# Two-layer encoder with rotary, bucket-biased and latent attention plus squared-ReLU MLPs

A Trainium2 kernel in Tile, and a series of changes to it. Each change is traced through the code, then its result is given.

The kernel runs a 256-token encoder of width 1024 through two layers, each with attention and a squared-ReLU MLP. Every weight chunk is loaded into one of three `raw` buffers and split by `split_piece` into F32R tiles `whi` and `wlo`, so that `mm3` forms a product from three matmuls on TensorE. ScalarE makes most of the rounded copies and the activations, VectorE the subtractions, ropes and maxima, and GpSimd the tables and inverse roots. The prologue of layer 0 is written in a fixed order inside `tc.manual_schedule()`, and generators such as `qk_b` feed projection steps into it and into the attention loop. Tiles of one tag share a fixed number of slots, and the semaphores are derived from the reads and writes in code order, besides the dependencies that `hold` adds by hand.

## The inputs

The reference program's inputs, by name, type and shape:

~~~text
x: float32 [1, 256, 1024]
norm_mix_g: float32 [2, 1024]
norm_mlp_g: float32 [2, 1024]
ab_w_in: float32 [1, 1024, 2304]
a_q_norm_g: float32 [1, 64]
a_k_norm_g: float32 [1, 64]
ab_w_out: float32 [1, 1024, 1024]
rel_bias: float32 [32, 8]
c_w_down: float32 [1, 1024, 416]
c_q_norm_g: float32 [1, 256]
c_kv_norm_g: float32 [1, 128]
c_w_uq: float32 [1, 256, 1536]
c_w_ukv: float32 [1, 128, 2048]
c_w_out: float32 [1, 1024, 1024]
mlp_w1: float32 [2, 1024, 4096]
mlp_w2: float32 [2, 4096, 1024]
final_norm_g: float32 [1024]
~~~

## The kernel

This version passes the check below. Parts that the changes do not touch are left out, as marked.

~~~python
import math
from contextlib import ExitStack
from itertools import chain
import numpy as np
import concourse.bass as bass
import concourse.tile as tile
from concourse import mybir
from concourse._compat import with_exitstack
F32 = mybir.dt.float32
F32R = mybir.dt.float32r
BF16 = mybir.dt.bfloat16
AF = mybir.ActivationFunctionType
OP = mybir.AluOpType
AX = mybir.AxisListType
PSUM = bass.MemoryType.PSUM
DRAM = bass.MemoryType.DRAM
P = 128
D = 1024
S = 256
NT = S // P
KT = D // P
GRID_W = 64
EPS = 1e-6
NEG = -1e30
HA = 8
HB = 8
HC = 16
DFF = 4096
CW = 2048
BRANCHES = ((128, 1), (512, 4), (2048, 16))
NUM_BUCKETS = 32
REL_MAX_DISTANCE = 1024
G_MIX, G_MLP, G_CQ, G_CKV = 0, 16, 32, 34
N_G = 36
R_AQ, R_AK, R_FIN = 0, 64, 128
N_R = 128 + D
K_COSA, K_SINA, K_CS, K_KR, K_ID, K_FLIP = 0, 128, 256, 512, 768, 896
N_K = 1024
def shape_constants():
    f = np.float32
    def inv_freq(dim):
        return np.power(f(10000.0), -np.arange(0, dim, 2, dtype=f) / f(dim), dtype=f)
    row = np.repeat(np.arange(S // GRID_W, dtype=f), GRID_W)
    col = np.tile(np.arange(GRID_W, dtype=f), S // GRID_W)
# ... lines 45 to 77 left out
    oh[NUM_BUCKETS, len(d):] = NEG
    return c, oh
def weight_chunks():
    order = [("qA", 0), ("qA", 1), ("kvA", 0)]
    order += [("qkB", i) for i in range(4)] + [("vB", 0), ("vB", 1)]
    order += [("outA", i) for i in range(4)]
    for l in range(2):
        if l == 1:
            order += [("down", 0), ("down", 1), ("uq", 0), ("uq", 1), ("ukv", 0)]
            order += [("outC", i) for i in range(4)]
        for u in range(17):
            if u < 16:
                order.append((f"w1_{l}", u))
            if u > 0:
                order.append((f"w2_{l}", u - 1))
    return order
RAW_BUFS, W_BUFS, LEAD = 3, 8, 4
N_SPIN = 12
SHARE_AB = (0, 2, 1, 0, 0, 1, 2, 2)
SHARE_C = (1, 1, 2, 1, 1, 2) + (1,) * 10
SIDE_STEPS = (1, 1, 2, 1, 1, 1, 1, 1, 1)
ORDER = weight_chunks()
N_CH = len(ORDER)
def pack_weights(ab_w_in, ab_w_out, c_w_down, c_w_uq, c_w_ukv, c_w_out, mlp_w1, mlp_w2):
    win, wout = ab_w_in[0], ab_w_out[0]
    def kmajor(w):
        r, c = w.shape
        return w.reshape(r // P, P, c).transpose(1, 0, 2).reshape(P, -1)
    perm = np.concatenate([np.arange(64) + 64 * h for j in range(4) for h in (j, j + 4)])
    qa = win[:, :512][:, perm]
    kva, qb, kb, vb = win[:, 512:768], win[:, 768:1280], win[:, 1280:1792], win[:, 1792:2304]
    wout = np.concatenate([wout[:512][perm], wout[512:]], 0)
    kr = c_w_down[0][:, 384:]
    krs = np.concatenate([kr[:, 16:], kr[:, :16]], 1)
    down = np.concatenate([c_w_down[0][:, :384], krs, krs, kr, kr], 1)
# ... lines 113 to 116 left out
    for i, (name, j) in enumerate(ORDER):
# ... lines 118 to 121 left out
        elif name == "qkB":
            half, which = divmod(j, 2)
            a = kmajor((qb, kb)[which][:, 256 * half:256 * half + 256])
        elif name == "vB":
            a = kmajor(vb[512 * j:512 * j + 512])
        elif name in ("outA", "outC"):
            w = wout if name == "outA" else c_w_out[0]
            kh, c = divmod(j, 2)
            a = kmajor(w[512 * kh:512 * kh + 512, 512 * c:512 * c + 512])
# ... lines 131 to 136 left out
        elif name.startswith("w1"):
            a = kmajor(mlp_w1[int(name[3])][:, 256 * j:256 * j + 256])
        else:
            a = kmajor(mlp_w2[int(name[3])][256 * j:256 * j + 256])
        out[i] = a
    return out
@with_exitstack
def encoder(ctx: ExitStack, tc: tile.TileContext, x, xg, wall, grow, const, onehot, relb, out):
    nc = tc.nc
    cp = ctx.enter_context(tc.tile_pool(name="cp", bufs=1))
    wp = ctx.enter_context(tc.tile_pool(name="wp", bufs=1))
    ap = ctx.enter_context(tc.tile_pool(name="ap", bufs=1))
    sp = ctx.enter_context(tc.tile_pool(name="sp", bufs=4))
    ps = ctx.enter_context(tc.tile_pool(name="ps", bufs=1, space=PSUM))
    dp = ctx.enter_context(tc.tile_pool(name="dp", bufs=1, space=DRAM))
    def psum(tag, bufs):
        return ps.tile([P, 512], F32, name=tag, tag=tag, bufs=bufs)
    def mm_bank():
        return psum("mm", 4)
    def s_bank():
        return psum("s", 2)
    def t_bank():
        return psum("o", 2)
    def o_bank():
        return psum("o", 2)
    def small(n, bufs=4):
        return sp.tile([P, n], F32, name=f"sm{n}", tag=f"sm{n}", bufs=bufs)
    def work():
        return sp.tile([P, 512], F32, name="work", tag="work", bufs=5)
    def halves(z):
        return z.rearrange("p (m t) -> p m t", m=2)
    raws, parts, done = {}, {}, set()
    at = {"take": 0, "piece": 0, "quarter": 0}
    def load(i, pieces=1):
        if i >= N_CH:
            return
        raws[i] = wp.tile([P, CW], F32, name="raw", tag="raw", bufs=RAW_BUFS)
        for q in range(pieces):
            s = slice(q * CW // pieces, (q + 1) * CW // pieces)
            nc.sync.dma_start(raws[i][:, s], wall[i, :, s])
    def split_piece(cast=nc.scalar.copy):
        i, q = divmod(at["piece"], 4)
        n = 2 if i >= 5 else 1
        at["piece"] += n
        if q % 2 == 0:
            parts[i, q // 2] = [wp.tile([P, CW // 2], F32R, name=z, tag=z, bufs=W_BUFS) for z in ("whi", "wlo")]
        hi, lo = parts[i, q // 2]
        raw = raws[i][:, 512 * q:512 * (q + n)]
        s = slice(512 * (q % 2), 512 * (q % 2 + n))
        cast = cast(hi[:, s], raw)
        nc.vector.tensor_tensor(lo[:, s], raw, hi[:, s].bitcast(F32), op=OP.subtract)
        if q + n == 4:
            load(i + RAW_BUFS)
        return cast
    def pump(n=2):
        for _ in range(n):
            p = at["piece"]
            if p >= 4 * N_CH or p >= at["quarter"] + LEAD:
                return
            if p % 4 == 0 and p // 4 >= 4 and p // 4 - 4 not in done:
                return
            split_piece()
    def quarter(n=2):
        at["quarter"] += 1
        pump(n)
    def take(name, j, n, whole=True):
        i = at["take"]
        assert ORDER[i] == (name, j), (ORDER[i], name, j)
        at["take"] += 1
        while whole and at["piece"] < 4 * i + 4:
            split_piece()
        def operand(k, c=slice(None)):
            half, kk = divmod(k, n // 2)
            return tuple(z.rearrange("p (k c) -> p k c", k=n // 2)[:, kk, c] for z in parts[i, half])
        return i, operand
    ALL = slice(None)
    def cols(i, n=P):
        return slice(i * n, i * n + n)
    def mm3(out, a, b, first, last):
        (ah, al), (bh, bl) = a, b
        nc.tensor.matmul(out, ah, bh, start=first, stop=False)
        nc.tensor.matmul(out, ah, bl, start=False, stop=False)
        return nc.tensor.matmul(out, al, bh, start=False, stop=last)
    def pair(z, *idx):
        return z[0][idx], z[1][idx]
    def tok(z, k, t):
        return pair(z, ALL, k, cols(t))
    g = cp.tile([P, N_G], F32, name="g")
    xgt = ap.tile([P, N_G + KT * S], F32, name="xgt", tag="OT0")
    def xT(k):
        return xgt[:, N_G + k * S:N_G + k * S + S]
    def load_x(eng, a, b):
        lo, hi = (N_G + k * S if k else 0 for k in (a, b))
        eng.dma_start(xgt[:, lo:hi], xg[:, lo:hi])
    def hold(dma, ins):
        tc.add_manual_dep(dma.ins, ins.ins.name, mybir.DependencyInfo(
            mybir.DependencyClass.Sync, mybir.DependencyReason.DATA), reason="hold")
# ... lines 234 to 241 left out
    kc = cp.tile([P, N_K], F32, name="kc")
    xh = cp.tile([P, NT, D], F32, name="xh")
    for i in range(2):
        raws[i] = wp.tile([P, CW], F32, name="raw", tag="raw", bufs=RAW_BUFS)
# ... lines 246 to 251 left out
    junk = cp.tile([P, 512], BF16, name="junk")
    mhalf = cp.tile([P, 18], F32, name="mhalf")
    nc.gpsimd.memset(mhalf, -0.5)
    ones = cp.tile([P, P], F32, name="ones")
    nc.gpsimd.memset(ones, 1.0)
    hTs = ap.tile([P, KT, 2, S], F32R, name="hTs", tag="hTs")
    hT = [hTs[:, :, i] for i in range(2)]
    def rsqrt(u, n, dst):
        y, z = (small(18)[:, :n] for _ in range(2))
        if len(u.shape) == 3:
            y, z, dst = (v.rearrange("p (t h) -> p t h", t=u.shape[1]) for v in (y, z, dst))
            m = mhalf[:, :n].rearrange("p (t h) -> p t h", t=u.shape[1])
        else:
            m = mhalf[:, :n]
        nc.gpsimd.tensor_tensor(y, u, m, op=OP.pow)
        nc.gpsimd.tensor_tensor(z, y, y, op=OP.mult)
        nc.gpsimd.tensor_tensor(z, z, u, op=OP.mult)
        nc.gpsimd.tensor_scalar(z, z, -0.5, 1.5, op0=OP.mult, op1=OP.add)
        nc.gpsimd.tensor_tensor(dst, y, z, op=OP.mult)
    def squares(part, t, c):
        nc.scalar.activation(junk, xh[:, t, cols(c, 512)], AF.Square, accum_out=part[:, 2 * c + t:2 * c + t + 1])
    def mean_of(part, u):
        nc.gpsimd.tensor_tensor(u, part[:, 0:2], part[:, 2:4], op=OP.add)
        nc.gpsimd.tensor_scalar(u, u, 1.0 / D, EPS, op0=OP.mult, op1=OP.add)
    def mean_square(name):
        part, u = small(4), cp.tile([P, NT], F32, name=f"u{name}")
        for t in range(NT):
            for c in range(2):
                squares(part, t, c)
        mean_of(part, u)
        return u
    def row_scales(bank, which, columns):
        for t in range(NT):
            dg = sp.tile([P, P], F32, name="dg", tag="dg", bufs=4)
            nc.vector.tensor_scalar(dg, ident, columns(t), None, op0=OP.mult)
            nc.tensor.matmul(bank[:, which * S + t * P:which * S + t * P + P], ones, dg, start=True, stop=True)
    def attention(heads, fill, dst):
        n = len(heads)
        sb, prob, sums, pts = {}, {}, {}, {}
        def scores(h):
            if h < n:
                sb[h] = s_bank()
                heads[h]["scores"](sb[h])
        def maxima(h):
            if h < n:
                prob[h] = sp.tile([P, NT, S], F32, name="prob", tag="prob", bufs=3)
                sums[h] = small(2)
                heads[h]["max"](h, sb[h], prob[h])
        def exps(h):
            if h < n:
                heads[h]["exp"](h, sb.pop(h), prob[h], sums[h])
        def norm(h):
            if h < n:
                r = small(2)
                nc.vector.reciprocal(r, sums[h])
                for i in range(NT):
                    nc.vector.tensor_scalar(prob[h][:, i], prob[h][:, i], r[:, i:i + 1], None, op0=OP.mult)
# ... lines 309 to 317 left out
        def values(j):
            ob = o_bank()
            with tc.high_priority(60):
                for c in range(NT):
                    for s in range(2):
                        nc.tensor.matmul(ob[64 * s:64 * s + 64, :S], heads[2 * j + s]["v"](c),
                                         pts[2 * j + s][:, cols(c, S)], start=c == 0, stop=c == NT - 1)
            nc.scalar.copy(dst[0][:, j], ob[:, :S])
            nc.vector.tensor_tensor(dst[1][:, j], ob[:, :S], dst[0][:, j].bitcast(F32), op=OP.subtract)
        for h in range(n):
            flipped = heads[h]["flip"]
            pt = t_bank()
            for c in range(NT):
                for i in range(NT):
                    q = NT - 1 - i if flipped else i
                    turned = nc.tensor.transpose(pt[:, c * S + q * P:c * S + q * P + P], prob[h][:, i, cols(c)],
                                                 flip if flipped else ident)
            pts[h] = sp.tile([P, 512], F32, name="pts", tag="pts", bufs=3)
            nc.scalar.copy(pts[h], pt)
            with tc.high_priority(20):
                scores(h + 2)
# ... lines 339 to 341 left out
            with ExitStack() as order:
                if h >= n - 2:
                    order.enter_context(tc.issue_after(turned.ins))
                fill(h, 0)
            if h % 2 == 0 and h > 0:
                values(h // 2 - 1)
            fill(h, 1)
# ... lines 349 to 352 left out
    def scaled_softmax(scale, nscale):
        nb = {}
        def mx(h, sb, p):
            m, nb[h] = small(2), small(2)
            nc.vector.reduce_max(m, halves(sb), axis=AX.X)
            nc.vector.tensor_tensor(nb[h], m, nscale, op=OP.mult)
        def ex(h, sb, p, l):
            for i in range(NT):
                nc.scalar.activation(p[:, i], sb[:, cols(i, S)], AF.Exp, bias=nb[h][:, i:i + 1],
                                     scale=scale[:, i:i + 1], accum_out=l[:, i:i + 1])
        return {"max": mx, "exp": ex, "flip": False}
    def residual(acc, t, c, scale=None):
        dst = xh[:, t, cols(c, 512)]
        with tc.high_priority():
            if scale is None:
                nc.vector.tensor_tensor(dst, acc, dst, op=OP.add)
            else:
                nc.vector.scalar_tensor_tensor(dst, acc, scale, dst, op0=OP.mult, op1=OP.add)
    def turn(c, t, gbase):
        with tc.high_priority():
# ... lines 373 to 378 left out
            nc.vector.tensor_tensor(gv, pv, g[:, gbase + 4 * c:gbase + 4 * c + 4][:, :, None].to_broadcast([P, 4, P]),
                                    op=OP.mult)
            hi, lo = hT[0][:, ks, cols(t)], hT[1][:, ks, cols(t)]
            nc.scalar.copy(hi, gv)
            nc.vector.tensor_tensor(lo, gv, hi.bitcast(F32), op=OP.subtract)
    class Later:
        todo = None
        def put(self, *a):
            self.todo = a
        def flush(self):
            if self.todo is not None:
                turn(*self.todo)
                self.todo = None
    later = Later()
    def out_first(name, src, acc):
        for c in range(2):
            i, w = take(name, c, 4)
            acc[c] = [mm_bank() for _ in range(NT)]
            for k in range(4):
                for t in range(NT):
                    mm3(acc[c][t], tok(src, k, t), w(k), k == 0, False)
                if k == 3:
                    done.add(i)
                quarter()
                yield
# ... lines 404 to 421 left out
    def mlp(l, final, store):
        h2, down_w = {}, {}
        acc = {}
        with tc.tile_pool(name=f"mlp{l}", bufs=3) as mp:
            if final:
                grw = mp.tile([P, D], F32, name="grw", bufs=1)
                nc.gpsimd.dma_start(grw, bass.AP(tensor=grow.tensor, offset=grow.offset + R_FIN,
                                                 ap=[[0, P], [1, D]]))
            def activate(u, m, bank):
                if m == 0:
                    h2[u] = [mp.tile([P, 2, S], F32R, name=z, tag=z) for z in ("h2h", "h2l")]
                hi, lo = (z[:, m] for z in h2[u])
                v = halves(work())
                nc.scalar.copy(v[:, 0], bank[:, S:])
                nc.vector.tensor_tensor(v[:, 0], bank[:, :S], v[:, 0], op=OP.add)
                nc.vector.scalar_tensor_tensor(v[:, 1], v[:, 0], 0.0, v[:, 0], op0=OP.max, op1=OP.mult)
                nc.scalar.copy(hi, v[:, 1])
                nc.vector.tensor_tensor(lo, v[:, 1], hi.bitcast(F32), op=OP.subtract)
            def rows(bank, w, m, ks):
                for k in ks:
                    wh, wl = w(k, cols(m))
                    nc.tensor.matmul(bank, wh, hTs[:, k].rearrange("p a t -> p (a t)"), start=k == 0, stop=False)
                    nc.tensor.matmul(bank[:, S:], wl, hT[0][:, k], start=False, stop=k == 7)
            def up(u):
                i, w = take(f"w1_{l}", u, 8)
                for m in range(2):
                    hb = s_bank()
                    for ks in (range(4), range(4, 8)):
                        rows(hb, w, m, ks)
                        if ks[0] == 4:
                            if m == 1:
                                done.add(i)
                            activate(u, m, hb)
                        quarter()
            def down(u, c, t):
                i, w = down_w[u]
                for k in range(2):
                    mm3(acc[c, t], tok(h2[u], k, t), w(k, cols(c, 512)), u + k == 0,
                        k == 1 and u == (14 if final and c == 1 else 15))
            first = [take(f"w1_{l}", 0, 8)]
            hb = [[s_bank() for _ in range(2)], [mm_bank() for _ in range(2)]]
            for ks in (range(4), range(4, 8)):
                for u in range(2):
                    if len(first) < 2 and u == 1:
                        first.append(take(f"w1_{l}", 1, 8))
                    for m in range(2):
# ... lines 468 to 474 left out
            rs2 = cp.tile([P, NT], F32, name=f"rs2{l}")
# ... lines 476 to 503 left out
            for t in range(NT):
                y = mp.tile([P, D], F32, name="y", tag="y", bufs=2)
                sq = small(4)
                def add(acc_part, lo, hi, t=t):
                    dst = xh[:, t, lo:hi]
                    nc.vector.scalar_tensor_tensor(dst, acc_part, rs2[:, t:t + 1], dst, op0=OP.mult, op1=OP.add)
                def square(q, lo, hi, t=t, sq=sq):
                    nc.scalar.activation(junk[:, :hi - lo], xh[:, t, lo:hi], AF.Square, accum_out=sq[:, q:q + 1])
                def gain(eng, lo, hi, t=t, y=y):
                    eng.tensor_tensor(y[:, lo:hi], xh[:, t, lo:hi], grw[:, lo:hi], op=OP.mult)
                down(14, 0, t)
                down(15, 0, t)
# ... lines 516 to 543 left out
    with tc.tile_pool(name="l0", bufs=1) as lp:
        qA = [lp.tile([P, 4, S], F32R, name=f"qA{s}") for s in range(2)]
        kdA = lp.tile([P, 2, S], F32R, name="kdA")
        klA = lp.tile([P, 2, S], F32R, name="klA")
        vA = lp.tile([P, NT, P], F32, name="vA")
        qB = [lp.tile([P, 4, S], F32R, name=f"qB{s}") for s in range(2)]
        kdB = lp.tile([P, HB, S], F32R, name="kdB")
        klB = lp.tile([P, HB, S], F32R, name="klB")
        vB = lp.tile([P, NT, 512], F32, name="vB")
        early = ap.tile([P, 5 * P], F32, name="early", tag="OT1")
        tab = early[:, :4 * P].rearrange("p (a t e) -> p a t e", a=4, t=NT)
        gaq = early[:, 4 * P:]
        rs_b = lp.tile([P, S], F32, name="rs_b")
        fq = lp.tile([P, HA, NT], F32, name="fq")
        nfq = lp.tile([P, HA, NT], F32, name="nfq")
        rq0 = lp.tile([P, NT], F32, name="rq0")
        rb = lp.tile([NUM_BUCKETS + 1, HB], F32, name="rb")
        OT = [ap.tile([P, KT, S], F32R, name=f"OT{i}", tag=f"OT{i}") for i in range(2)]
        oh = sp.tile([P, 512], F32, name="oh", tag="prob", bufs=3)
        nc.vector.memset(rb, 1.0)
        for s in range(2):
            other = slice(64 - 64 * s, 128 - 64 * s)
            nc.gpsimd.memset(klA[other, s].bitcast(F32), 0.0)
            nc.gpsimd.memset(klB[other, s::2].bitcast(F32), 0.0)
        nc.gpsimd.dma_start(gaq, bass.AP(tensor=grow.tensor, offset=grow.offset, ap=[[0, P], [1, P]]))
        nc.gpsimd.dma_start(oh[:NUM_BUCKETS + 1, :], onehot)
        nc.gpsimd.dma_start(rb[:NUM_BUCKETS, :], relb)
        bias = {}
        def load_bias(j):
            bias[j] = lp.tile([P, 2, 3 * P], F32, name="bias", tag="bias", bufs=2)
            nc.sync.dma_start(bias[j], bass.AP(tensor=line_d.tensor, offset=line_d.offset + 4 * S * j,
                                               ap=[[1, P], [2 * S, 2], [1, 3 * P]]))
        def rope_a(a, src, heads, i, t):
            b = work()
            v = src.rearrange("p (h e) -> p h e", e=64)
            av, bv = (z[:, :64 * heads].rearrange("p (h e) -> p h e", e=64) for z in (a, b))
            cs, sn = tab[:, i, t], tab[:, i + 1, t]
            nc.vector.tensor_tensor(av, v, cs[:, None, :].to_broadcast([P, heads, 64]), op=OP.mult)
            nc.vector.tensor_tensor(bv[:, :, 0:32], v[:, :, 32:64],
                                    sn[:, None, 0:32].to_broadcast([P, heads, 32]), op=OP.mult)
            nc.vector.tensor_tensor(bv[:, :, 32:64], v[:, :, 0:32],
                                    sn[:, None, 32:64].to_broadcast([P, heads, 32]), op=OP.mult)
            nc.vector.tensor_tensor(a, a, b[:, :64 * heads], op=OP.add)
        def stack(dst, src, col):
            sides = [(s, cols(s, 64), cols(1 - s, 64)) for s in range(2)]
            for s, own, _ in sides:
                nc.scalar.copy(dst[s][own, col[0], col[1]], src[own])
            for s, own, other in sides:
                nc.vector.tensor_tensor(dst[s][other, col[0], col[1]], src[own],
                                        dst[s][own, col[0], col[1]].bitcast(F32), op=OP.subtract)
        sums = sp.tile([P, NT, 10], F32, name="sums", tag="sums", bufs=1)
        st = sp.tile([P, NT, 9], F32, name="st", tag="st", bufs=1)
        fa = lp.tile([P, NT, 9], F32, name="fa")
        kr = sp.tile([P, NT, P], F32, name="kr", tag="pts", bufs=3)
        part, rk = small(4), small(4)
        ua = cp.tile([P, NT], F32, name="ua")
        eu = small(2)
        qr = {}
        def rs0(t):
            return fa[:, t, 8:9]
        def tables():
            for gi in range(2):
                for t in range(NT):
                    cs, sn = kc[:, K_COSA + 64 * t:K_COSA + 64 * t + 64], kc[:, K_SINA + 64 * t:K_SINA + 64 * t + 64]
                    gv = gaq[:, cols(gi, 64)]
                    nc.gpsimd.tensor_tensor(tab[:, 2 * gi, t], cs, gv, op=OP.mult)
                    nc.gpsimd.tensor_tensor(tab[:, 2 * gi + 1, t, 0:32], sn[:, 0:32], gv[:, 32:64], op=OP.mult)
                    nc.gpsimd.tensor_tensor(tab[:, 2 * gi + 1, t, 32:64], sn[:, 32:64], gv[:, 0:32], op=OP.mult)
        def sums_q(t):
            sq = work()
            nc.scalar.activation(sq, acc[t], AF.Square)
            nc.vector.reduce_sum(sums[:, t, 0:8], sq.rearrange("p (h e) -> p h e", e=64), axis=AX.X)
        def sums_k():
            sk = work()
            for t in range(NT):
                nc.scalar.activation(sk[:, cols(t)], acckv[t][:, :P], AF.Square)
            for t in range(NT):
                nc.vector.reduce_sum(sums[:, t, 8:10], sk[:, cols(t)].rearrange("p (h e) -> p h e", e=64), axis=AX.X)
        def norms():
            mean_of(part, ua)
            nc.gpsimd.tensor_scalar(eu, ua, EPS, None, op0=OP.mult)
            for t in range(NT):
                nc.gpsimd.tensor_scalar(sums[:, t], sums[:, t], 1.0 / 64, eu[:, t:t + 1], op0=OP.mult, op1=OP.add)
            rsqrt(sums[:, :, 8:10], 4, rk)
            nc.gpsimd.tensor_copy(st[:, :, 0:8], sums[:, :, 0:8])
            nc.gpsimd.tensor_copy(st[:, :, 8], ua)
            rsqrt(st, 18, fa.rearrange("p t h -> p (t h)"))
            nc.gpsimd.tensor_scalar(rq0, fa[:, :, 8], 0.125, None, op0=OP.mult)
            f = fa.rearrange("p t h -> p h t")[:, 0:8]
            nc.gpsimd.tensor_scalar(fq, f, 0.125, None, op0=OP.mult)
            nc.gpsimd.tensor_scalar(nfq, f, -0.125, None, op0=OP.mult)
        def rope_q(t):
            qr[t] = sp.tile([P, 512], F32, name="qr", tag="prob", bufs=3)
            rope_a(qr[t], acc[t], HA, 0, t)
        def turn_q(t):
            pt = t_bank()
            for j in range(4):
                nc.tensor.transpose(pt[:, cols(j)], qr[t][:, cols(j)], ident)
            stack(qA, pt.rearrange("p (j q) -> p j q", j=4), (ALL, cols(t)))
        def scale_k():
            for t in range(NT):
                for gq in range(2):
                    nc.vector.tensor_scalar(kr[:, t, cols(gq, 64)], kr[:, t, cols(gq, 64)],
                                            rk[:, 2 * t + gq:2 * t + gq + 1], None, op0=OP.mult)
        def turn_k():
            pk = o_bank()
            for t in range(NT):
                nc.tensor.transpose(pk[:, cols(t)], kr[:, t], ident)
            for s in range(2):
                own, other = cols(s, 64), cols(1 - s, 64)
                nc.scalar.copy(kdA[own, s], pk[own, :S])
                nc.scalar.copy(kdA[other, s], pk[own, :S])
            for s in range(2):
                own = cols(s, 64)
                nc.vector.tensor_tensor(klA[own, s], pk[own, :S], kdA[own, s].bitcast(F32), op=OP.subtract)
        def values_a():
            for t in range(NT):
                nc.scalar.activation(vA[:, t], acckv[t][:, P:2 * P], AF.Copy, scale=rs0(t))
        def spread():
            rsp = o_bank()
            row_scales(rsp, 0, rs0)
            nc.scalar.copy(rs_b, rsp[:, :S])
        def qk_b(half):
            i, w = take("qkB", 2 * half, 8)
            pb = mm_bank()
            q = work()
            for t in range(NT):
                for z in range(2):
                    for k in range(4 * z, 4 * z + 4):
                        mm3(pb[:, cols(t, S)], tok(hT, k, t), w(k), k == 0, k == 7)
                    if t + z == 2:
                        done.add(i)
                    quarter()
                    yield
            i, w = take("qkB", 2 * half + 1, 8)
            kb = mm_bank()
            for m in range(2):
                for z in range(2):
                    for k in range(4 * z, 4 * z + 4):
                        mm3(kb[:, cols(m, S)], w(k, cols(m)), pair(hT, ALL, k), k == 0, k == 7)
                    if m + z == 2:
                        done.add(i)
                    if (m, z) == (1, 1 - half):
                        for t in range(NT):
                            nc.scalar.activation(q[:, cols(t, S)], pb[:, cols(t, S)], AF.Copy, scale=rq0[:, t:t + 1])
                    quarter()
                    yield
            pt = mm_bank()
            for m in range(2):
                for t in range(NT):
                    nc.tensor.transpose(pt[:, m * S + t * P:m * S + t * P + P],
                                        q[:, t * S + m * P:t * S + m * P + P], flip)
            two = slice(2 * half, 2 * half + 2)
            stack(qB, halves(pt), (two, ALL))
            kf = work()
            nc.vector.tensor_tensor(halves(kf), halves(kb), rs_b[:, None, :].to_broadcast([P, 2, S]), op=OP.mult)
            for s in range(2):
                own, other = cols(s, 64), cols(1 - s, 64)
                hs = slice(4 * half + s, 4 * half + s + 3, 2)
                nc.scalar.copy(kdB[own, hs], halves(kf[own]))
                nc.vector.tensor_tensor(klB[own, hs], halves(kf[own]), kdB[own, hs].bitcast(F32), op=OP.subtract)
                nc.scalar.copy(kdB[other, hs], halves(kf[own]))
            yield
        def v_b():
# ... lines 708 to 720 left out
        def scores_two(q, kd, kl, s, j, order):
            def f(sb):
                for i in range(NT):
                    o = sb[:, cols(i, S)]
                    nc.tensor.matmul(o, q[s][:, j, cols(order[i])], kd, start=True, stop=False)
                    nc.tensor.matmul(o, q[s][:, j, cols(order[i])], kl, start=False, stop=True)
            return f
        def head_a(h):
            j, s = divmod(h, 2)
            return {"scores": scores_two(qA, kdA[:, s], klA[:, s], s, j, (0, 1)),
                    "v": lambda c: vA[:, c, cols(s, 64)],
                    **scaled_softmax(fq[:, 2 * j + s], nfq[:, 2 * j + s])}
        def head_b(h):
            j, s = divmod(h, 2)
            nb = {}
            def mx(n, sb, p):
                m, nb[0] = small(2), small(2)
                for i in range(NT):
                    nc.vector.tensor_tensor_reduce(
                        out=p[:, i], in0=sb[:, cols(i, S)], in1=bias[j][:, s, i * P:i * P + S],
                        op0=OP.add, op1=OP.max, scale=1.0, scalar=-3.0e38, accum_out=m[:, i:i + 1])
                nc.vector.tensor_scalar(nb[0], m, -1.0, None, op0=OP.mult)
                if s == 1 and j < 2:
                    load_bias(j + 2)
            def ex(n, sb, p, l):
                for i in range(NT):
                    nc.scalar.activation(p[:, i], p[:, i], AF.Exp, bias=nb[0][:, i:i + 1],
                                         accum_out=l[:, i:i + 1])
            return {"scores": scores_two(qB, kdB[:, h], klB[:, h], s, j, (1, 0)), "max": mx, "exp": ex,
                    "v": lambda c: vB[:, c, cols(h, 64)], "flip": True}
        b0 = qk_b(0)
        acc = [mm_bank() for _ in range(NT)]
        acckv = [mm_bank() for _ in range(NT)]
        with tc.manual_schedule():
            spin = s_bank()
            for _ in range(N_SPIN):
                nc.tensor.matmul(spin, idle[:, :P], idle, start=True, stop=True)
            nc.gpsimd.tensor_copy(g, xgt[:, :N_G])
            for j in range(2):
                i, w = take("qA", j, 4, whole=False)
                for k in range(4):
                    kk = 4 * j + k
                    gc = xgt[:, G_MIX + kk:G_MIX + kk + 1]
                    cast = split_piece(nc.scalar.copy if kk else nc.vector.tensor_copy)
                    if kk == 2:
                        raws[2] = wp.tile([P, CW], F32, name="raw", tag="raw", bufs=RAW_BUFS)
                        hold(nc.sync.dma_start(raws[2], wall[2]), cast)
                        nc.sync.dma_start(kc, const)
                    if kk == 4:
                        nc.sync.dma_start(xh, x.rearrange("(t p) d -> p t d", p=P))
                    nc.scalar.activation(hT[0][:, kk], xT(kk), AF.Copy, scale=gc)
                    nc.vector.scalar_tensor_tensor(hT[1][:, kk], xT(kk), gc, hT[0][:, kk].bitcast(F32),
                                                   op0=OP.mult, op1=OP.subtract)
                    for t in range(NT):
                        mm3(acc[t], tok(hT, kk, t), w(k), kk == 0, kk == 7)
                    at["quarter"] += 1
                done.add(i)
            tables()
            i, w = take("kvA", 0, 8, whole=False)
            def kv(q):
                for k in (2 * q, 2 * q + 1):
                    for t in range(NT):
                        mm3(acckv[t][:, :S], tok(hT, k, t), w(k), k == 0, k == 7)
                if q == 3:
                    done.add(i)
                at["quarter"] += 1
            def split(n):
                for _ in range(n):
                    split_piece()
            split(4)
            for t in range(NT):
                sums_q(t)
            kv(0)
            lines = o_bank()
            nc.tensor.matmul(lines[:HB, :], rb, oh[:NUM_BUCKETS + 1, :], start=True, stop=True)
            split(1)
            rope_q(0)
            kv(1)
            line_d = dp.tile([HB, 2 * S], F32, name="line_d")
            ls = sp.tile([P, 512], F32, name="ls", tag="pts", bufs=3)
            nc.scalar.copy(ls[:HB, :], lines[:HB, :])
            nc.gpsimd.dma_start(line_d, ls[:HB, :])
            split(1)
            squares(part, 0, 0)
            squares(part, 0, 1)
            kv(2)
            split(1)
            squares(part, 1, 0)
            squares(part, 1, 1)
            kv(3)
            rope_q(1)
            sums_k()
            norms()
            split(1)
            next(b0)
            turn_q(0)
            next(b0)
            split(1)
            for t in range(NT):
                rope_a(kr[:, t], acckv[t][:, :P], 2, 2, t)
            split(1)
            turn_q(1)
            next(b0)
            scale_k()
            for n in range(4):
                next(b0)
                if n < 2:
                    split(2)
            values_a()
            turn_k()
            next(b0)
            spread()
        for j in range(2):
            load_bias(j)
        oacc = {}
        def filler():
            b1 = qk_b(1)
            for _ in range(2):
                next(b1)
                yield
            yield from b0
            yield from b1
            yield from v_b()
            yield "second"
            yield from out_first("outA", OT, oacc)
        fl = filler()
        phase = [0]
        def fill(h, part):
            if phase[0] == 0:
                n = 1 if h < 7 else 100
            else:
                n = SHARE_AB[h - 8] if part == 0 and h < 16 else 0
            if h < 0:
                n = 1
            for _ in range(n):
                r = next(fl, None)
                if r == "second":
                    phase[0] = 1
                    return
                if r is None and n == 100:
                    return
        attention([head_a(h) for h in range(HA)] + [head_b(h) for h in range(HB)], fill, OT)
# ... lines 863 to 866 left out
    with tc.tile_pool(name="l1", bufs=1) as lp:
        cqT = [lp.tile([P, 2, S], F32R, name=f"cqT{i}") for i in range(2)]
        ckT = [lp.tile([P, S], F32R, name=f"ckT{i}") for i in range(2)]
        qT = lp.tile([P, HC, S], F32, name="qT")
        kT = lp.tile([P, HC, S], F32, name="kT")
        vC = lp.tile([P, NT, D], F32, name="vC")
        kra = lp.tile([P, S], F32, name="kra")
        both = lp.tile([P, 2 * NT], F32, name="both")
        sc, nsc = both[:, :NT], both[:, NT:]
        OT = [ap.tile([P, KT, S], F32R, name=f"OT{i}", tag=f"OT{i}") for i in range(2)]
# ... lines 877 to 879 left out
        sqs = sp.tile([P, 2, S], F32, name="sqs", tag="prob", bufs=3)
        ckg = sp.tile([P, 2, S], F32, name="ckg", tag="prob", bufs=3)
        def after_down(m):
            v = pd[m][:, :S]
            if m == M_KR:
                nc.scalar.copy(kra, v)
            elif m == M_CK:
                nc.scalar.activation(ckg[:, 0], v, AF.Copy, scale=g[:, G_CKV:G_CKV + 1])
                nc.scalar.activation(ckg[:, 1], v, AF.Square)
            else:
                gc = g[:, G_CQ + m:G_CQ + m + 1]
                nc.scalar.activation(cqT[0][:, m], v, AF.Copy, scale=gc)
                nc.vector.scalar_tensor_tensor(cqT[1][:, m], v, gc, cqT[0][:, m].bitcast(F32),
                                               op0=OP.mult, op1=OP.subtract)
                nc.scalar.activation(sqs[:, m], v, AF.Square)
        u1 = mean_square("c")
        for j in range(2):
            i, w = take("down", j, 4)
            for n, m in enumerate(order):
                for k in range(4):
                    kk = 4 * j + k
                    mm3(pd[m][:, :S], w(k, cols(m)), pair(hT, ALL, kk), kk == 0, kk == 7)
                if n == 3:
                    done.add(i)
# ... lines 904 to 907 left out
        def latent():
# ... lines 909 to 927 left out
            nc.vector.tensor_tensor(ckf[:, :S], ckg[:, 0], pr[:, :S], op=OP.mult)
            nc.scalar.copy(ckT[0], ckf[:, :S])
            nc.vector.tensor_tensor(ckT[1], ckf[:, :S], ckT[0].bitcast(F32), op=OP.subtract)
            tr, krb = work(), work()
            nc.vector.tensor_tensor(tr[:, :S], kc[:, K_KR:K_KR + S], pr[:, S:], op=OP.mult)
# ... lines 933 to 950 left out
        side = latent()
        next(side)
        up = chain(q_up(0), q_up(1))
        for n in range(6):
            last = next(up)
            if n == 2:
                with tc.issue_after(last.ins):
                    next(side)
        iv, wv = take("ukv", 0, 2)
        def k_up(q):
            pb = mm_bank()
            for m in range(2):
                mm3(pb[:, cols(m, S)], wv(0, cols(2 * q + m)), ckT, True, True)
            nc.vector.tensor_copy(kT[64:128, 4 * q:4 * q + 4],
                                  kra[64:128][:, None, :].to_broadcast([64, 4, S]))
            pv = halves(pb)
            nc.scalar.copy(kT[0:64, 4 * q:4 * q + 3:2], pv[0:64])
            nc.scalar.copy(kT[0:64, 4 * q + 1:4 * q + 4:2], pv[64:128])
        k_up(0)
        quarter(1)
        for c in range(2):
            for t in range(NT):
                pb = mm_bank()
                mm3(pb, pair(ckT, ALL, cols(t)), wv(1, cols(c, 512)), True, True)
                nc.scalar.copy(vC[:, t, cols(c, 512)], pb)
            quarter(1)
        oacc = {}
# ... lines 978 to 992 left out
        def fill(h, part):
            if h < 0 or part == 1 or h >= 16:
                n = 0
            else:
                n = SHARE_C[h] if phase[0] == 0 else int(h >= 8)
            for _ in range(n):
                if next(fl, None) == "second":
                    phase[0] = 1
        def head_c(h):
            def scores(sb):
                for i in range(NT):
                    nc.tensor.matmul(sb[:, cols(i, S)], qT[:, h, cols(i)], kT[:, h], start=True, stop=True)
            return {"scores": scores, "v": lambda c: vC[:, c, cols(h, 64)], **soft}
# ... lines 1006 to 1011 left out
def kernel(x, norm_mix_g, norm_mlp_g, ab_w_in, a_q_norm_g, a_k_norm_g, ab_w_out, rel_bias, c_w_down,
# ... lines 1013 to 1017 left out
    def column(v):
        return v.reshape(-1, P).T
# ... lines 1020 to 1032 left out
    args = [nc.dram_tensor(f"in_{k}", v.shape, mybir.dt.from_np(v.dtype), kind="ExternalInput").ap()
            for k, v in arrays.items()]
    out = nc.dram_tensor("out_0", (S, D), F32, kind="ExternalOutput").ap()
# ... lines 1036 to 1040 left out
~~~

## The check

Each version is built for the chip and then run in the instruction-level simulator with its race detector on. The run must end, and the outputs must be finite and agree with the reference within bounds. A version can fail by a data race (a PSUM bank conflict among them), a semaphore race, a deadlock, NaN or inf, wrong values, a read of memory that it has not written, or a refusal by the build. The simulator fills memory that was never written with NaN and refuses most reads of bytes that still belong to an earlier tile. Tile gives a tile its slot at its first write; tiles of one tag take their slots in the order in which the code first writes them, while other ready work may be reordered; a deadlock over slots is found when the kernel is built.

## Change 1, to the kernel above

~~~diff
--- before.py
+++ after.py
@@ -683,7 +683,7 @@
                         mm3(kb[:, cols(m, S)], w(k, cols(m)), pair(hT, ALL, k), k == 0, k == 7)
                     if m + z == 2:
                         done.add(i)
-                    if (m, z) == (1, 1 - half):
+                    if m == 1 and z == 0:
                         for t in range(NT):
                             nc.scalar.activation(q[:, cols(t, S)], pb[:, cols(t, S)], AF.Copy, scale=rq0[:, t:t + 1])
                     quarter()
@@ -761,7 +761,7 @@
                 for k in range(4):
                     kk = 4 * j + k
                     gc = xgt[:, G_MIX + kk:G_MIX + kk + 1]
-                    cast = split_piece(nc.scalar.copy if kk else nc.vector.tensor_copy)
+                    cast = split_piece()
                     if kk == 2:
                         raws[2] = wp.tile([P, CW], F32, name="raw", tag="raw", bufs=RAW_BUFS)
                         hold(nc.sync.dma_start(raws[2], wall[2]), cast)
~~~

The scaling of `pb` by `rq0` into `q` in `qk_b` now comes at `m == 1 and z == 0` for both halves, and the first weight cast joins the others on ScalarE. Two things are to be checked: whether `norms()` has written `rq0` and the matmuls have completed `pb` before the step of `b0` that reads them, and whether `q` gets a `work` slot at its earlier first write.

`b0` is `qk_b(0)`: four yields in its `t`, `z` loops, four in its `m`, `z` loops, one at the end. `norms()` stands before the first `next(b0)` and writes `rq0`. The fourth step issues the last matmuls into `pb`, those of `t == 1` up to `k == 7`. With `half` 0 the scaling moves from the eighth step to the seventh, still behind both writers, so ScalarE waits for both. With `half` 1 the old condition was already `(1, 0)`.

The tag `work` has five slots. Eight tiles are first written before `q`: `idle`, two `sq`, the `b` of each `rope_q`, `sk`, and two `b` of the `kr` ropes. The last reader of each, a spin matmul, a `reduce_sum` or the closing add in `rope_a`, also precedes the seventh step. `values_a()` and `turn_k()`, which run between the two steps, take no `work` tile. So `q` stays the ninth, and its slot depends on nothing later.

The first cast writes the same `hi` on ScalarE, and that `hi` is subtracted from `raw` to give `lo`.

Verdict: it passes the check.

Result: the version passed the check.

## Change 2, on top of change 1

~~~diff
--- before.py
+++ after.py
@@ -92,7 +92,7 @@
                 order.append((f"w2_{l}", u - 1))
     return order
 RAW_BUFS, W_BUFS, LEAD = 3, 8, 4
-N_SPIN = 12
+N_SPIN = 9
 SHARE_AB = (0, 2, 1, 0, 0, 1, 2, 2)
 SHARE_C = (1, 1, 2, 1, 1, 2) + (1,) * 10
 SIDE_STEPS = (1, 1, 2, 1, 1, 1, 1, 1, 1)
@@ -174,7 +174,7 @@
         for q in range(pieces):
             s = slice(q * CW // pieces, (q + 1) * CW // pieces)
             nc.sync.dma_start(raws[i][:, s], wall[i, :, s])
-    def split_piece(cast=nc.scalar.copy):
+    def split_piece():
         i, q = divmod(at["piece"], 4)
         n = 2 if i >= 5 else 1
         at["piece"] += n
@@ -183,7 +183,7 @@
         hi, lo = parts[i, q // 2]
         raw = raws[i][:, 512 * q:512 * (q + n)]
         s = slice(512 * (q % 2), 512 * (q % 2 + n))
-        cast = cast(hi[:, s], raw)
+        cast = nc.scalar.copy(hi[:, s], raw)
         nc.vector.tensor_tensor(lo[:, s], raw, hi[:, s].bitcast(F32), op=OP.subtract)
         if q + n == 4:
             load(i + RAW_BUFS)
@@ -585,10 +585,9 @@
                                     sn[:, None, 32:64].to_broadcast([P, heads, 32]), op=OP.mult)
             nc.vector.tensor_tensor(a, a, b[:, :64 * heads], op=OP.add)
         def stack(dst, src, col):
-            sides = [(s, cols(s, 64), cols(1 - s, 64)) for s in range(2)]
-            for s, own, _ in sides:
+            for s in range(2):
+                own, other = cols(s, 64), cols(1 - s, 64)
                 nc.scalar.copy(dst[s][own, col[0], col[1]], src[own])
-            for s, own, other in sides:
                 nc.vector.tensor_tensor(dst[s][other, col[0], col[1]], src[own],
                                         dst[s][own, col[0], col[1]].bitcast(F32), op=OP.subtract)
         sums = sp.tile([P, NT, 10], F32, name="sums", tag="sums", bufs=1)
@@ -652,10 +651,8 @@
             for s in range(2):
                 own, other = cols(s, 64), cols(1 - s, 64)
                 nc.scalar.copy(kdA[own, s], pk[own, :S])
+                nc.vector.tensor_tensor(klA[own, s], pk[own, :S], kdA[own, s].bitcast(F32), op=OP.subtract)
                 nc.scalar.copy(kdA[other, s], pk[own, :S])
-            for s in range(2):
-                own = cols(s, 64)
-                nc.vector.tensor_tensor(klA[own, s], pk[own, :S], kdA[own, s].bitcast(F32), op=OP.subtract)
         def values_a():
             for t in range(NT):
                 nc.scalar.activation(vA[:, t], acckv[t][:, P:2 * P], AF.Copy, scale=rs0(t))
@@ -766,7 +763,6 @@
                         raws[2] = wp.tile([P, CW], F32, name="raw", tag="raw", bufs=RAW_BUFS)
                         hold(nc.sync.dma_start(raws[2], wall[2]), cast)
                         nc.sync.dma_start(kc, const)
-                    if kk == 4:
                         nc.sync.dma_start(xh, x.rearrange("(t p) d -> p t d", p=P))
                     nc.scalar.activation(hT[0][:, kk], xT(kk), AF.Copy, scale=gc)
                     nc.vector.scalar_tensor_tensor(hT[1][:, kk], xT(kk), gc, hT[0][:, kk].bitcast(F32),
@@ -775,7 +771,6 @@
                         mm3(acc[t], tok(hT, kk, t), w(k), kk == 0, kk == 7)
                     at["quarter"] += 1
                 done.add(i)
-            tables()
             i, w = take("kvA", 0, 8, whole=False)
             def kv(q):
                 for k in (2 * q, 2 * q + 1):
@@ -787,47 +782,45 @@
             def split(n):
                 for _ in range(n):
                     split_piece()
-            split(4)
-            for t in range(NT):
-                sums_q(t)
+            split(2)
+            sums_q(0)
+            split(1)
+            sums_q(1)
+            split(1)
             kv(0)
             lines = o_bank()
             nc.tensor.matmul(lines[:HB, :], rb, oh[:NUM_BUCKETS + 1, :], start=True, stop=True)
+            rope_q(0)
             split(1)
-            rope_q(0)
             kv(1)
             line_d = dp.tile([HB, 2 * S], F32, name="line_d")
             ls = sp.tile([P, 512], F32, name="ls", tag="pts", bufs=3)
             nc.scalar.copy(ls[:HB, :], lines[:HB, :])
             nc.gpsimd.dma_start(line_d, ls[:HB, :])
-            split(1)
             squares(part, 0, 0)
             squares(part, 0, 1)
+            split(1)
             kv(2)
-            split(1)
             squares(part, 1, 0)
             squares(part, 1, 1)
+            split(1)
+            rope_q(1)
             kv(3)
-            rope_q(1)
             sums_k()
             norms()
             split(1)
             next(b0)
             turn_q(0)
+            for t in range(NT):
+                rope_a(kr[:, t], acckv[t][:, :P], 2, 2, t)
             next(b0)
-            split(1)
-            for t in range(NT):
-                rope_a(kr[:, t], acckv[t][:, :P], 2, 2, t)
-            split(1)
             turn_q(1)
             next(b0)
             scale_k()
-            for n in range(4):
+            for _ in range(4):
                 next(b0)
-                if n < 2:
-                    split(2)
+            turn_k()
             values_a()
-            turn_k()
             next(b0)
             spread()
         for j in range(2):
~~~

The prologue is re-ordered, with splits, `xh` load, ropes and `turn_k` moved, `N_SPIN` lowered, the copy/subtract loops of `stack` and `turn_k` merged, and the `tables()` call taken out. Two things are to be checked: whether every read of `kdA` or `dst[s]` by a subtraction follows the copy that writes it, and whether `tab` is written before `rope_a` reads it.

Each trip of the merged loop in `stack` issues `nc.scalar.copy(dst[s][own, col[0], col[1]], src[own])` and then the subtraction that reads those 64 partitions. The result goes to the other 64 partitions, and the second trip uses `dst[1]`. In `turn_k` the copy into `kdA[own, s]` stands directly before the subtraction into `klA[own, s]`; `kdA[other, s]` is read by no subtraction. This place holds.

`tab` is columns 0 to 511 of `early`, and `gaq` is columns 512 to 639. The gpsimd DMA into `gaq` fills only the latter. Columns 0 to 511 get their values from the twelve products in `tables()`, and the diff deletes the call that stood after the `qA` loop.

`rope_q(0)` then calls `rope_a(qr[t], acc[t], HA, 0, t)`. Its first product reads `cs`, which is `tab[:, 0, 0]`, columns 0 to 63 of `early`. No instruction has written them, so there is no writer to wait for. The rope multiplies never-written bytes; a chip would rotate the queries by whatever those bytes hold.

Verdict: it reads memory that it has not written, or goes out of bounds.

Result: the version read memory that it had not written, or went out of bounds.

~~~text
RuntimeError: Attempt to read data for sbuf tensor early_113 (id: 28) accessed memory that's uninitialized
~~~

## Change 3, on top of change 1

~~~diff
--- before.py
+++ after.py
@@ -92,7 +92,7 @@
                 order.append((f"w2_{l}", u - 1))
     return order
 RAW_BUFS, W_BUFS, LEAD = 3, 8, 4
-N_SPIN = 12
+N_SPIN = 9
 SHARE_AB = (0, 2, 1, 0, 0, 1, 2, 2)
 SHARE_C = (1, 1, 2, 1, 1, 2) + (1,) * 10
 SIDE_STEPS = (1, 1, 2, 1, 1, 1, 1, 1, 1)
@@ -174,7 +174,7 @@
         for q in range(pieces):
             s = slice(q * CW // pieces, (q + 1) * CW // pieces)
             nc.sync.dma_start(raws[i][:, s], wall[i, :, s])
-    def split_piece(cast=nc.scalar.copy):
+    def split_piece():
         i, q = divmod(at["piece"], 4)
         n = 2 if i >= 5 else 1
         at["piece"] += n
@@ -183,7 +183,7 @@
         hi, lo = parts[i, q // 2]
         raw = raws[i][:, 512 * q:512 * (q + n)]
         s = slice(512 * (q % 2), 512 * (q % 2 + n))
-        cast = cast(hi[:, s], raw)
+        cast = nc.scalar.copy(hi[:, s], raw)
         nc.vector.tensor_tensor(lo[:, s], raw, hi[:, s].bitcast(F32), op=OP.subtract)
         if q + n == 4:
             load(i + RAW_BUFS)
@@ -585,10 +585,9 @@
                                     sn[:, None, 32:64].to_broadcast([P, heads, 32]), op=OP.mult)
             nc.vector.tensor_tensor(a, a, b[:, :64 * heads], op=OP.add)
         def stack(dst, src, col):
-            sides = [(s, cols(s, 64), cols(1 - s, 64)) for s in range(2)]
-            for s, own, _ in sides:
+            for s in range(2):
+                own, other = cols(s, 64), cols(1 - s, 64)
                 nc.scalar.copy(dst[s][own, col[0], col[1]], src[own])
-            for s, own, other in sides:
                 nc.vector.tensor_tensor(dst[s][other, col[0], col[1]], src[own],
                                         dst[s][own, col[0], col[1]].bitcast(F32), op=OP.subtract)
         sums = sp.tile([P, NT, 10], F32, name="sums", tag="sums", bufs=1)
@@ -652,10 +651,8 @@
             for s in range(2):
                 own, other = cols(s, 64), cols(1 - s, 64)
                 nc.scalar.copy(kdA[own, s], pk[own, :S])
+                nc.vector.tensor_tensor(klA[own, s], pk[own, :S], kdA[own, s].bitcast(F32), op=OP.subtract)
                 nc.scalar.copy(kdA[other, s], pk[own, :S])
-            for s in range(2):
-                own = cols(s, 64)
-                nc.vector.tensor_tensor(klA[own, s], pk[own, :S], kdA[own, s].bitcast(F32), op=OP.subtract)
         def values_a():
             for t in range(NT):
                 nc.scalar.activation(vA[:, t], acckv[t][:, P:2 * P], AF.Copy, scale=rs0(t))
@@ -766,7 +763,6 @@
                         raws[2] = wp.tile([P, CW], F32, name="raw", tag="raw", bufs=RAW_BUFS)
                         hold(nc.sync.dma_start(raws[2], wall[2]), cast)
                         nc.sync.dma_start(kc, const)
-                    if kk == 4:
                         nc.sync.dma_start(xh, x.rearrange("(t p) d -> p t d", p=P))
                     nc.scalar.activation(hT[0][:, kk], xT(kk), AF.Copy, scale=gc)
                     nc.vector.scalar_tensor_tensor(hT[1][:, kk], xT(kk), gc, hT[0][:, kk].bitcast(F32),
@@ -787,47 +783,45 @@
             def split(n):
                 for _ in range(n):
                     split_piece()
-            split(4)
-            for t in range(NT):
-                sums_q(t)
+            split(2)
+            sums_q(0)
+            split(1)
+            sums_q(1)
+            split(1)
             kv(0)
             lines = o_bank()
             nc.tensor.matmul(lines[:HB, :], rb, oh[:NUM_BUCKETS + 1, :], start=True, stop=True)
+            rope_q(0)
             split(1)
-            rope_q(0)
             kv(1)
             line_d = dp.tile([HB, 2 * S], F32, name="line_d")
             ls = sp.tile([P, 512], F32, name="ls", tag="pts", bufs=3)
             nc.scalar.copy(ls[:HB, :], lines[:HB, :])
             nc.gpsimd.dma_start(line_d, ls[:HB, :])
-            split(1)
             squares(part, 0, 0)
             squares(part, 0, 1)
+            split(1)
             kv(2)
-            split(1)
             squares(part, 1, 0)
             squares(part, 1, 1)
+            split(1)
+            rope_q(1)
             kv(3)
-            rope_q(1)
             sums_k()
             norms()
             split(1)
             next(b0)
             turn_q(0)
+            for t in range(NT):
+                rope_a(kr[:, t], acckv[t][:, :P], 2, 2, t)
             next(b0)
-            split(1)
-            for t in range(NT):
-                rope_a(kr[:, t], acckv[t][:, :P], 2, 2, t)
-            split(1)
             turn_q(1)
             next(b0)
             scale_k()
-            for n in range(4):
+            for _ in range(4):
                 next(b0)
-                if n < 2:
-                    split(2)
+            turn_k()
             values_a()
-            turn_k()
             next(b0)
             spread()
         for j in range(2):
~~~

The prologue is re-ordered, with splits, `xh` load, ropes and `turn_k` moved, `N_SPIN` lowered and the copy/subtract loops of `stack` and `turn_k` merged; `tables()` stays after the `qA` loop. Two things are to be checked: whether `tab` is written before `rope_q(0)` reads it, and whether the fewer explicit splits still give each `take` its `whi`/`wlo` pieces with slots free.

`nc.sync.dma_start(kc, const)` runs at `kk == 2`, and the gpsimd DMA into `gaq` stands ahead of the loop; `tables()` follows both. Its products fill `tab`: four of 64 columns and eight of 32, 512 in all. `rope_q(0)` comes after `kv(0)`, so every `cs` and `sn` it reads has an earlier writer, and VectorE waits for GpSimd.

The `qA` loop splits pieces 0 to 7. `split(2)` and two `split(1)` bring 8 to 11, all of `kvA`, before `kv(0)`. Four more single splits make `at["piece"]` 16 before the first `next(b0)`, which is what chunk 3 needs. `at["quarter"]` is then 12 and `LEAD` is 4, so `pump` adds one piece in each of four steps: 20, enough for chunk 4.

The eight `whi` and eight `wlo` slots hold chunks 0 to 3. Chunk 4 reuses those of chunk 0, whose matmuls precede it and whose index is in `done`. Chunk 5, which `pump` splits from the fifth step on, reuses those of chunk 1 in the same way, and a later `take` splits what is missing itself. `xh` is still loaded before `squares`, `turn_k()` still follows `scale_k()`, and each merged subtraction follows its copy.

Verdict: it passes the check.

Result: the version passed the check.

## Change 4, to the kernel above

~~~diff
--- before.py
+++ after.py
@@ -652,7 +652,9 @@
             for s in range(2):
                 own, other = cols(s, 64), cols(1 - s, 64)
                 nc.scalar.copy(kdA[own, s], pk[own, :S])
-                nc.scalar.copy(kdA[other, s], pk[own, :S])
+            for s in range(2):
+                own, other = cols(s, 64), cols(1 - s, 64)
+                nc.scalar.copy(kdA[other, s], kdA[own, s].bitcast(F32))
             for s in range(2):
                 own = cols(s, 64)
                 nc.vector.tensor_tensor(klA[own, s], pk[own, :S], kdA[own, s].bitcast(F32), op=OP.subtract)
~~~

In `turn_k`, the copies into `kdA[other, s]` get their own loop and read `kdA[own, s]`, viewed as F32, in place of `pk[own, :S]`. Two things are to be checked: whether copying the already rounded `kdA[own, s]` gives the other half the value that a copy from `pk` gives, and whether each such read follows the write of `kdA[own, s]` and touches nothing still to be overwritten.

`pk` holds the transposed keys as F32, and `kdA` is F32R. `nc.scalar.copy(kdA[own, s], pk[own, :S])` rounds them once. The replaced line rounded the same `pk[own, :S]` again for the other half. The new source is the rounded value, the same four bytes seen as F32, and rounding a value that F32R already represents returns it. Both halves therefore hold the same 64 by 256 numbers, which `scores_two` needs in `kd`.

`own` is partitions 0 to 63 for `s` 0 and 64 to 127 for `s` 1. The first loop writes `kdA[own, s]` for both `s`. The new loop reads exactly these blocks and writes partitions 64 to 127 at index 0 and 0 to 63 at index 1. The blocks are disjoint, so no input is overwritten, for the subtractions of the third loop either.

Writer and reader share ScalarE. The Trainium skill, page "VectorE: DVE Perf Modes", says a same-engine read-after-write needs a semaphore; Tile supplies it, as the write comes first in the code.

Verdict: it passes the check.

Result: the version passed the check.
